# A change to a kernel

A Trainium2 kernel in raw Bass. Each change is traced through the code before it is run; then its result is given, and at the end why.

## The inputs

From the reference program:

~~~python
D_MODEL = 1024
BATCH = 1
SEQ = 256
DEPTH = 2
CHUNK = 64
Q_BLOCK = 128
N_MEM = 256
H_A = 4
DQK_A = 64
DV_A = 2 * DQK_A
H_B = 4
DH_B = 64
LEFT_CHUNKS = 8
REL_MAX = 128
H_C = 4
DH_C = 64
H_IDX = 8
D_IDX = 64
TOPK_MAX = 256
D_MIX = H_A * DV_A + H_B * DH_B + H_C * DH_C
SPLITS = (H_A * 2 * DQK_A, H_A * 2 * DQK_A, H_A * DV_A,
          H_B * DH_B, H_B * DH_B, H_B * DH_B,
          H_C * DH_C, H_C * DH_C, H_C * DH_C,
          H_IDX * D_IDX, D_IDX, H_IDX)
N_IN = sum(SPLITS)
H_X = 4
DH_X = D_MODEL // H_X
D_FF = 2816
N_EXPERTS = 8
TOP_K = 2
D_FF_E = 3584
ALPHA = (2.0 * DEPTH) ** 0.25
BETA = (8.0 * DEPTH) ** -0.25
LN_EPS = 1e-5
RMS_EPS = 1e-6
NEG_INF = -1e30
kernel_name = "hybrid_chunk_causal_diff_band_dsa_moe_encoder"
_drawn_inputs = setup_inputs
def setup_inputs(seed: int = 0) -> dict:
    key = jax.random.key(seed)
    ks = jax.random.split(key, 27)
    def nrm(k, shape, scale):
        return jax.random.normal(k, shape, jnp.float32) * scale
    n_dense = (DEPTH + 1) // 2
    n_moe = DEPTH // 2
    return {
        'x': nrm(ks[0], (BATCH, SEQ, D_MODEL), 1.0),
        'mem': nrm(ks[1], (BATCH, N_MEM, D_MODEL), 1.0),
        'w_in': nrm(ks[2], (DEPTH, D_MODEL, N_IN), D_MODEL ** -0.5),
        'lam_q1': nrm(ks[3], (DEPTH, DQK_A), 0.1),
        'lam_k1': nrm(ks[4], (DEPTH, DQK_A), 0.1),
        'lam_q2': nrm(ks[5], (DEPTH, DQK_A), 0.1),
        'lam_k2': nrm(ks[6], (DEPTH, DQK_A), 0.1),
        'diff_norm_g': 1.0 + nrm(ks[7], (DEPTH, DV_A), 0.02),
        'rel_bias': nrm(ks[8], (DEPTH, H_B, 2 * REL_MAX + 1), 0.1),
        'w_out': nrm(ks[9], (DEPTH, D_MIX, D_MODEL), D_MIX ** -0.5 * BETA),
        'ln1_g': 1.0 + nrm(ks[10], (DEPTH, D_MODEL), 0.02),
        'ln1_b': nrm(ks[11], (DEPTH, D_MODEL), 0.02),
        'xattn_wq': nrm(ks[12], (DEPTH, D_MODEL, D_MODEL), D_MODEL ** -0.5),
        'xattn_wk': nrm(ks[13], (DEPTH, D_MODEL, D_MODEL), D_MODEL ** -0.5),
        'xattn_wv': nrm(ks[14], (DEPTH, D_MODEL, D_MODEL), D_MODEL ** -0.5),
        'xattn_wo': nrm(ks[15], (DEPTH, D_MODEL, D_MODEL), D_MODEL ** -0.5 * BETA),
        'ln2_g': 1.0 + nrm(ks[16], (DEPTH, D_MODEL), 0.02),
        'ln2_b': nrm(ks[17], (DEPTH, D_MODEL), 0.02),
        'ffn_w1': nrm(ks[18], (n_dense, D_MODEL, D_FF), D_MODEL ** -0.5),
        'ffn_w3': nrm(ks[19], (n_dense, D_MODEL, D_FF), D_MODEL ** -0.5),
        'ffn_w2': nrm(ks[20], (n_dense, D_FF, D_MODEL), D_FF ** -0.5 * BETA),
        'moe_router': nrm(ks[21], (n_moe, D_MODEL, N_EXPERTS), D_MODEL ** -0.5),
        'moe_w1': nrm(ks[22], (n_moe, N_EXPERTS, D_MODEL, D_FF_E), D_MODEL ** -0.5),
        'moe_w3': nrm(ks[23], (n_moe, N_EXPERTS, D_MODEL, D_FF_E), D_MODEL ** -0.5),
        'moe_w2': nrm(ks[24], (n_moe, N_EXPERTS, D_FF_E, D_MODEL), D_FF_E ** -0.5 * BETA),
        'ln3_g': 1.0 + nrm(ks[25], (DEPTH, D_MODEL), 0.02),
        'ln3_b': nrm(ks[26], (DEPTH, D_MODEL), 0.02),
    }
def setup_inputs(seed=0):
    import zlib
    import numpy as np
    out = dict(_drawn_inputs(seed))
    spreads = {}
    factors = {'diff_norm_g': 5.533, 'rel_bias': 7.602}
    for name, (base, spread) in spreads.items():
        noise = np.random.default_rng([zlib.crc32(name.encode()), seed]).standard_normal(out[name].shape)
        drawn = base * np.exp(spread * noise) if base else spread * noise
        out[name] = __import__('jax').numpy.asarray(drawn.astype(out[name].dtype))
    for name, factor in factors.items():
        out[name] = (out[name] * factor).astype(out[name].dtype)
    return out
~~~

## The kernel

This version passes the check below. Parts that the changes do not touch are left out, as marked.

~~~python
import math
from contextlib import ExitStack
import numpy as np
import concourse.bass as bass
from concourse import mybir
P = 128
F32 = mybir.dt.float32
F32R = mybir.dt.float32r
BF16 = mybir.dt.bfloat16
I32 = mybir.dt.int32
ALU = mybir.AluOpType
ACT = mybir.ActivationFunctionType
# ... lines 13 to 28 left out
    def __init__(self, sem, per_layer, step=1):
        self.sem, self.per_layer, self.step = sem, per_layer, step
# ... lines 31 to 36 left out
        self.eng, self.sem, self.n = eng, sem, 0
# ... lines 38 to 110 left out
at = PLAN.index(("tile", "KX3", "a"))
PLANS[0] = [x for x in PLANS[0][:at] + PLANS[0][at + 1:at + 5] + PLANS[0][at:at + 1] + PLANS[0][at + 5:]]
INNER = [("ahead", "KX2", "a")]
STEPS_DONE = [(x, layer) for plan, layer in ((PLANS[0], 0), (INNER, 0), (PLANS[1], 1)) for x in plan]
TILES = [(x[1], layer + (x[0] == "ahead")) for x, layer in STEPS_DONE if x[0] in ("tile", "ahead", "sums")]
TILE_NO = {tile: i for i, tile in enumerate(TILES)}
FOUR = {"OA0": 4, "OA1": 5, "TC1": 4, "YA1": 4, "TX2": 4, "HX2": 4, "HT2": 4, "HF2": 4,
        "TC2": 5, "YB1": 5, "TX3": 5, "HX3": 5, "HT3": 5, "HF3": 5}
BANK = {}
for tile in TILES:
    if tile in (("HT2", 0), ("HT3", 0)):
        BANK[tile] = 5 if tile[0] == "HT2" else 0
    elif tile[0] in FOUR and tile not in (("HF2", 1), ("HF3", 1)):
        BANK[tile] = FOUR[tile[0]]
    else:
        BANK[tile] = 6 + sum(b >= 6 for b in BANK.values()) % 2
EARLIER = {tile: [t for t in TILES[:i] if BANK[t] == BANK[tile]][-1:] for i, tile in enumerate(TILES)}
LAST = {x[1]: "v" if x[2] == "s" else x[2] for x in PLAN + PLANS[1] if x[0] == "tile"}
TAKEN_NO = {tile: sum(LAST[t[0]] == LAST[tile[0]] for t in TILES[:i + 1]) for i, tile in enumerate(TILES)}
# ... lines 130 to 136 left out
SLOTS = 3
def through(group):
    return GROUPS.index("C0" if group == "B0" else group) + 1
def hybrid_encoder(nc, x, mem, w_in, lam_q1, lam_k1, lam_q2, lam_k2, diff_norm_g, rel_bias, w_out,
                   ln1_g, ln1_b, xattn_wq, xattn_wk, xattn_wv, xattn_wo, ln2_g, ln2_b,
                   ffn_w1, ffn_w3, ffn_w2, moe_router, moe_w1, moe_w3, moe_w2, ln3_g, ln3_b, out):
    _, SEQ, D = x.shape
    N_MEM = mem.shape[1]
    DEPTH = w_in.shape[0]
    N_IN = w_in.shape[2]
    D_FF = ffn_w1.shape[2]
    N_EXPERTS, D_FF_E = moe_w1.shape[1], moe_w1.shape[3]
    KT = D // P
    TB = SEQ // P
    ALPHA = (2.0 * DEPTH) ** 0.25
    assert (SEQ, N_MEM, D, TB, KT, DEPTH) == (256, 256, 1024, 2, 8, 2)
# ... lines 153 to 170 left out
    PAIRS = D_FF // (2 * P)
    assert PAIRS % 2 == 1 and PAIRS * 2 * P == D_FF
    FFN = len(PIECES[0])
    INSIDE = FFN + 3 * PAIRS - 1
    FFN_LAST = INSIDE + len(PIECES[1])
    BEGINS = [0, INSIDE, FFN_LAST + 1]
    PIECE_NO = {piece: begin + i for begin, part in zip(BEGINS, PIECES) for i, piece in enumerate(part)}
# ... lines 178 to 180 left out
    REFILL = {(ends(name, layer) if (name, layer) != ("KX2", 1) else name, layer): g
              for (name, layer), g in PIECE_NO.items()}
    ALL = BEGINS[2] + len(PIECES[2])
    EXTRA = (2 * SEQ - 1) // (P + 1)
    assert EXTRA == 3 and TB == 2
    with ExitStack() as ctx:
        def sb(name, shape, dt=F32):
            return ctx.enter_context(nc.sbuf_tensor(name, shape, dt))
        def sem(name):
            return ctx.enter_context(nc.semaphore(name))
        PS = ctx.enter_context(nc.psum_tensor("PS", [P, 8, 512], F32))
        floats = {}
        arena_at = 0
        for name, n in (("RAW", SLOTS * PIECE), ("SPH", SLOTS * PIECE), ("SPL", SLOTS * PIECE),
                        ("QK", M_ALL * SEQ), ("VN", TB * D), ("KX", KT * N_MEM), ("VX", TB * D),
                        ("XTH", KT * SEQ), ("XTL", KT * SEQ), ("YMH", KT * N_MEM), ("YML", KT * N_MEM),
                        ("E", 3072), ("PT", 3072), ("H", TB * D),
# ... lines 198 to 203 left out
        def over(name, shape, dt=F32, region=None, at=0):
            return nc.alloc_sbuf_tensor_at(name, shape, dt, offset=arena_base + 4 * (floats[region or name] + at))
        RAW = over("RAW", [P, SLOTS * PIECE])
        SPH = over("SPH", [P, SLOTS * PIECE], F32R)
        SPL = over("SPL", [P, SLOTS * PIECE], F32R)
        QK = over("QK", [P, M_ALL, SEQ])
        H = over("H", [P, TB, D])
        N = sb("N", [P, TB, D])
# ... lines 212 to 219 stand in the diff
        PT = over("PT", [P, 3072])
        WI = sb("WI", [P, TB, H_IDX])
        GB = sb("GB", [P, 2, D])
        gb_at = nc.sbuf_base - 4 * 2 * D
        HK = over("HK", [P, 2, H_B, P])
# ... lines 225 to 248 left out
        wi_turned = PT[:, 0:SEQ]
# ... lines 250 to 257 left out
        EV = {
            "A0": E[:, 0:1024].rearrange("p (h k) -> p h k", k=P),
            "A1": E[:, 1024:3072].rearrange("p (h k) -> p h k", k=2 * P),
            "B0": E[:, 0:512].rearrange("p (h k) -> p h k", k=P),
            "C0": E[:, 512:1024].rearrange("p (h k) -> p h k", k=P),
            "B1": E[:, 1024:2048].rearrange("p (h k) -> p h k", k=2 * P),
            "C1": E[:, 2048:3072].rearrange("p (h k) -> p h k", k=2 * P),
            "X0": E[:, 0:1024].rearrange("p (h k) -> p h k", k=2 * P),
            "X1": E[:, 1024:2048].rearrange("p (h k) -> p h k", k=2 * P),
        }
        DOT = {1: E[:, 1024:3072].rearrange("p (h k) -> p h k", k=2 * P),
               0: E[:, 0:1024].rearrange("p (h k) -> p h k", k=P)}
# ... lines 270 to 293 left out
        def tile_bank(name, layer):
            return PS[:, BANK[name, layer], :]
# ... lines 296 to 304 left out
        S3H = {"a": SPH[:, second_free], "b": over("S3bh", [P, PIECE], F32R, "E")[:]}
        S3L = {"a": SPL[:, second_free], "b": over("S3bl", [P, PIECE], F32R, "PT", 1024)[:]}
        S2H = {"a": over("S2ah", [P, PIECE], F32R, "H")[:], "b": over("S2bh", [P, PIECE], F32R, "E", PIECE)[:]}
# ... lines 308 to 311 left out
        XGH = over("XGH", [P, KT, PAIR * P], F32R, "XTH")
        XGL = over("XGL", [P, KT, PAIR * P], F32R, "XTL")
# ... lines 314 to 317 left out
        LASTH, LASTL = [over(f"LAST{x}", [P, FE], F32R, f"XT{x}")[:] for x in "HL"]
        small_at = turned_at + 2 * FE
        small = over("small", [P, 2 * FE], F32, "RAW", small_at)
        SIL, HID = small[:, 0:FE], small[:, FE:2 * FE]
        ONES = over("ONES", [P, TB, PAIR * P], F32, "RAW", PIECE)
        ONET = over("ONET", [P, PAIR, TB, P], F32R, "RAW", small_at + 2 * FE)
        YH = over("YH", [P, HALF], F32R, "RAW", small_at + 2 * FE + PAIR * TB * P)[:]
        YL = over("YL", [P, HALF], F32R, "RAW", small_at + 2 * FE + PAIR * TB * P + HALF)[:]
# ... lines 326 to 331 stand in the diff
        iota_s = sb("iota_s", [P, 2 * P])
        before = sb("before", [P, P])
        ones = sb("ones", [P, P])
        router = sb("router", [P, KT, N_EXPERTS])
        logit = over("logit", [P, TB, 16], F32, "RAW", tables_at)
        best = over("best", [P, TB, 8], F32, "RAW", tables_at + 32)
# ... lines 338 to 401 left out
        rows_done = Signal(sem("rows_done"), 2)
        acc_ready = Signal(sem("acc_ready"), 16)
        sum_done = Signal(sem("sum_done"), 12)
        var_ready = Signal(sem("var_ready"), 8)
        rstd_ready = Signal(sem("rstd_ready"), 8)
        norm_done = Signal(sem("norm_done"), 6)
# ... lines 408 to 413 stand in the diff
        ffn_lo = sem("ffn_lo")
        ffn_down = sem("ffn_down")
        ffn_first_rows = sem("ffn_first_rows")
        def by_place(name):
            return {c: sem(f"{name}_{c}") for c in "ab"}
        loaded1, loaded3, loaded2 = by_place("loaded1"), by_place("loaded3"), by_place("loaded2")
# ... lines 420 to 474 left out
        def used(eng, g):
# ... lines 476 to 482 left out
            p, part = (g - FFN + 1) // 3, (g - FFN + 1) % 3
            if g == FFN_LAST:
                eng.wait_ge(ffn_down, PAIRS)
            elif g == FFN:
                eng.wait_ge(ffn_g, 1)
            elif g == FFN + 1:
                eng.wait_ge(ffn_u, 1)
            elif part == 0:
                eng.wait_ge(ffn_g, p + 1)
            elif part == 1:
                eng.wait_ge(ffn_down, p)
            else:
                eng.wait_ge(ffn_u, p + 1)
# ... lines 496 to 509 left out
        def _(sp):
            for b in range(TB):
                sp.dma_start(N[:, b, :], x[0, b * P:(b + 1) * P, :]).then_inc(s_x, 16)
            def small_rows():
                for b in range(TB):
                    sp.dma_start(E[:, b * D:(b + 1) * D], mem[0, b * P:(b + 1) * P, :]).then_inc(s_mem, 16)
                sp.wait_ge(rows_blank, 1)
                for i, (gg, bb) in enumerate([(ln3_g, ln3_b), (ln1_g, ln1_b), (ln2_g, ln2_b)]):
                    r = i * 2 * KT
                    first, layers = (KT, 1) if i == 0 else (0, DEPTH)
                    for rows, src in ((rows_g, gg), (rows_b, bb)):
                        sp.dma_start(rows[r + first:r + 2 * KT, :],
# ... lines 522 to 525 left out
            def layer_pieces(part):
# ... lines 527 to 530 left out
                for name, layer in PIECES[part]:
# ... lines 532 to 691 left out
        def _(pe):
            mm = pe.matmul
            def turn(dst, src, n=P):
                return pe.transpose(dst, src, iden[0:n, 0:n])
            def mm3(dst, wh, wl, xh, xl, start, stop):
                mm(dst, wh, xh, start=start, stop=False)
                mm(dst, wh, xl, start=False, stop=False)
                return mm(dst, wl, xh, start=False, stop=stop)
# ... lines 700 to 723 left out
            def taken(name, layer):
                who = LAST[name]
                pe.wait_ge(tile_taken[who], TAKEN_NO[name, layer])
# ... lines 727 to 750 left out
            def fold():
                pe.wait_ge(fold_ready, 1)
                mm(PS[:, 5, 64:64 + 2 * N_EXPERTS], ones[:], folds[:], start=True, stop=True).then_inc(fold_made, 1)
# ... lines 754 to 767 left out
            def project_small(g, layer):
                bank = begin("KI", layer)
                WH, WL = [w[:, 0:KT * P].rearrange("p (t n) -> p t n", t=KT) for w in parts(g)]
# ... lines 771 to 782 left out
            def project_turned(name, g, XH, XL, layer):
                bank = begin(name, layer)
                WH, WL = [by_tiles(w) for w in parts(g)]
# ... lines 786 to 794 left out
            def rows_product(dsts, g, XH, XL):
                WH, WL = [by_tiles(w) for w in parts(g)]
# ... lines 797 to 806 left out
            def accumulate(name, layer):
# ... lines 808 to 810 left out
                WH, WL = [by_half(w) for w in parts(PIECE_NO[name, layer])]
                first = j % 2 * (KT // 2)
# ... lines 813 to 902 left out
            def scores_x(b, layer):
                if b == 0:
                    taken(ends("KX3", layer), layer)
                group_free(f"X{b}", layer)
                for h in range(H_X):
                    if b == 0:
                        taken(f"QX{h}", layer)
                    for c in range(2):
                        last = mm(score(f"X{b}", h), QK[:, 2 * h + c, b * P:(b + 1) * P], KX[:, 2 * h + c, :],
# ... lines 912 to 926 left out
            def values_a(b, layer):
# ... lines 928 to 931 left out
                for name in ["VA0", "VA1"] + halves:
                    taken(name, layer)
                for h in range(H_A):
                    for k, part in enumerate(halves):
                        last = mm(bank[:, h * P:(h + 1) * P], PTV[part][:, h, :], VN[:, k, h * P:(h + 1) * P],
                                  start=(k == 0), stop=(k == len(halves) - 1))
                ready(last)
            def values_bc(b, layer):
                bank = begin(f"OBC{b}", layer)
                for name in ["VC"] + (["TB0", "TC0"] if b == 0 else ["TB1", "TB2", "TC1", "TC2"]):
                    taken(name, layer)
                for g, off in (("B", 512), ("C", 768)):
                    halves = [f"T{g}0"] if b == 0 else [f"T{g}1", f"T{g}2"]
                    for h in range(4):
                        c = off - 512 + h * 64
                        for k, part in enumerate(halves):
                            last = mm(bank[:, c:c + 64], PTV[part][:, h, :],
# ... lines 949 to 951 left out
            def values_x(h, layer):
                if h == 0:
                    for name in ("TX2", "TX3", "VX2", "VX3"):
                        taken(name, layer)
                bank = begin(f"OX{h}", layer)
                for c in range(2):
                    for k in range(2):
                        last = mm(bank[:, c * SEQ:(c + 1) * SEQ], VX[:, k, (2 * h + c) * P:(2 * h + c + 1) * P],
# ... lines 960 to 968 left out
            def tile(name, layer):
# ... lines 970 to 982 left out
                elif kind in ("QI", "QA", "KA", "QB", "KB", "QC", "KC", "QX"):
                    project_turned(name, g, XTH, XTL, layer)
                elif kind == "VX":
                    project_rows(name, g, YMH, YML, layer)
                elif kind[0] == "V":
                    project_rows(name, g, XTH, XTL, layer)
# ... lines 989 to 1001 left out
            def body(layer):
                pe.wait_ge(ffn_hidden, layer * PAIRS)
# ... lines 1004 to 1020 left out
            def feed_forward():
                FIRST_FFN = FFN
                def up(slot, split, bank, signal, first=False):
                    pe.wait_ge(lo_done, split)
                    r = slice(slot * PIECE, (slot + 1) * PIECE)
                    WH, WL = by_tiles(SPH[:, r]), by_tiles(SPL[:, r])
                    for m in range(2):
                        c = slice(m * P, (m + 1) * P)
# ... lines 1029 to 1036 stand in the diff
                    pe.wait_ge(ffn_lo, made_)
                    r = slice(slot * PIECE, (slot + 1) * PIECE)
                    WH, WL = by_rows(SPH[:, r]), by_rows(SPL[:, r])
                    for b in range(TB):
                        for f in range(2):
                            for half in range(2):
                                c = slice(half * HALF, (half + 1) * HALF)
                                q = slice(b * P, (b + 1) * P)
                                last = mm3(PS[:, 2 * half + b, :], FHH[:, f, q], FHL[:, f, q], WH[:, f, c],
                                           WL[:, f, c], first and f == 0, final and f == 1)
                        if final and b == 0:
# ... lines 1048 to 1067 stand in the diff
            def mixture():
                pe.wait_ge(chosen_done, 1)
                mm(PS[:, 5, 0:8], before[:], chosen[:, 0, :], start=True, stop=True)
                mm(PS[:, 5, 8:16], before[:], chosen[:, 1, :], start=True, stop=False)
                mm(PS[:, 5, 8:16], ones[:], chosen[:, 0, :], start=False, stop=True).then_inc(rank_ready, 1)
                mm(PS[:, 1, 0:8], ones[:], chosen[:, 0, :], start=True, stop=False)
                mm(PS[:, 1, 0:8], ones[:], chosen[:, 1, :], start=False, stop=True).then_inc(count_ready, 1)
                pe.wait_ge(rank_done, 1)
                pe.wait_ge(rows_hi, TB)
                def gather(m, part, k, width=PAIR * P):
                    rows = HRH if part == 0 else HRL
                    if part == 0:
                        pe.wait_ge(one_done, m + 1)
                        after(pe, silu_done, k)
                    for q, bank in enumerate(GATHER_BANKS):
                        if part == 1:
                            pe.wait_ge(gather_hi, m * 4 + (q + 1))
                        for t in range(2):
                            c = slice((2 * q + t) * P, (2 * q + t + 1) * P)
                            for b in range(TB):
                                last = mm(PS[:, bank, t * 2 * P:t * 2 * P + width], rows[:, b, c], ONE[:, b, 0:width],
                                          start=(b == 0), stop=(b == 1))
                        last.then_inc(gather_ready, 1)
                def up(c, which, k, x, fresh_lo=None):
                    after(pe, (lo1 if which == 0 else lo3)[c], k + 1)
                    if c == "a":
                        after(pe, silu_done if which == 0 else hidden_done, k)
                    WH, WL = (S1H, S1L) if which == 0 else (S3H, S3L)
                    WH, WL = [w[c].rearrange("p (t n) -> p t n", t=KT // 2) for w in (WH, WL)]
                    dst = PS[:, 2 + 2 * which, :]
                    ts = range(KT // 2) if c == "a" else range(KT // 2, KT)
                    s = slice(x * P, (x + 1) * P)
                    for i, t in enumerate(ts):
                        mm(dst, XGH[:, t, s], WH[:, i, :], start=(t == 0), stop=False)
                        mm(dst, XGH[:, t, s], WL[:, i, :], start=False, stop=False)
                    if fresh_lo is not None:
                        pe.wait_ge(gather_lo, fresh_lo)
                    for i, t in enumerate(ts):
                        last = mm(dst, XGL[:, t, s], WH[:, i, :], start=False, stop=(t == KT - 1))
                    last.then_inc((g_ready if which == 0 else u_ready)[c], 1)
# ... lines 1108 to 1113 left out
                def last_down(k, n):
                    after(pe, turned_done, k + 1)
                    for half in range(2):
                        q = slice(half * HALF, (half + 1) * HALF)
                        for c in "ab":
                            if half == 0:
                                after(pe, lo2[c], k + 1)
                            WH, WL = by_rows(S1H[c]), by_rows(S1L[c])
                            for f in range(2):
                                r = slice((f if c == "a" else 2 + f) * P, (f + 1 if c == "a" else 3 + f) * P)
                                last = mm3(PS[:, half, :], LASTH[:, r], LASTL[:, r], WH[:, f, q], WL[:, f, q],
                                           False, c == "b" and f == 1)
                        last.then_inc(w2_used["ab"[half]], 1)
                def down(c, k, n, first, final, earlier=True):
                    after(pe, lo2[c], k + 1)
                    if c == "a":
                        after(pe, turned_done, k + 1)
                        if first and earlier:
                            pe.wait_ge(y_lo, n * 2)
                    WH, WL = by_rows(S2H[c]), by_rows(S2L[c])
                    for f in range(2):
                        block = f if c == "a" else 2 + f
                        r = slice(block * P, (block + 1) * P)
                        for half in range(2):
                            q = slice(half * HALF, (half + 1) * HALF)
                            last = mm3(PS[:, half, :], HTH[:, r], HTL[:, r], WH[:, f, q], WL[:, f, q],
                                       first and block == 0, final and block == 3)
                    last.then_inc(w2_used[c], 1)
                def scatter(n, m, x, i, last_step=False):
# ... lines 1143 to 1149 left out
                    for k, part in enumerate(y_parts(half, last_step)):
                        last = mm(scatter_bank(i, last_step), ONET[:, x, b, :], part, start=(k == 0), stop=(k == 1))
# ... lines 1152 to 1160 left out
                def expert(n, m, x, earlier, next_gather=None, besides=None, final=False):
# ... lines 1162 to 1166 left out
                    up("a", 0, k0, x, m * 4 + 4 if x == 0 else None)
                    if earlier:
                        turn_hidden(k0 - 1)
                    up("b", 0, k0, x)
                    up("a", 1, k0, x)
                    up("b", 1, k0, x)
# ... lines 1173 to 1176 left out
                    up("a", 0, k, x)
                    turn_hidden(k - 1)
                    up("b", 0, k, x)
# ... lines 1180 to 1182 left out
                    up("a", 1, k, x)
                    up("b", 1, k, x)
# ... lines 1185 to 1288 left out
        def _(act):
            a = nc.scalar
            act.sem_inc(silu_done, 1)
            def high(dst, src):
                return a.activation(dst, src, ACT.Copy)
            def split(g):
                act.wait_ge(raw_loaded[g % SLOTS], 16 * (g // SLOTS + 1))
                if g >= SLOTS:
                    used(act, g - SLOTS)
                if is_small(g):
                    for dst, src in zip(small_places(SPH, g), small_raw(g)):
                        last = high(dst, src)
                else:
                    last = high(cut(SPH, g), cut(RAW, g))
                last.then_inc(hi_done, 1)
            split(0)
# ... lines 1305 to 1318 left out
            def turned(kind, layer):
                def affine(k):
                    name = f"{kind}{k}"
                    act.wait_ge(tile_ready, TILE_NO[name, layer] + 1)
                    for t in range(2):
                        last = a.activation(TURN[k][:, t * SEQ:(t + 1) * SEQ],
                                            tile_bank(name, layer)[:, t * SEQ:(t + 1) * SEQ],
# ... lines 1326 to 1339 left out
            def take(name, layer):
# ... lines 1341 to 1346 left out
                a.activation(dst, src, ACT.Copy).then_inc(tile_taken["a"], 1)
            def take_high(name, layer):
                act.wait_ge(tile_ready, TILE_NO[name, layer] + 1)
                dst, _, src = split_places(name, layer)
                if name[:2] == "YA":
                    last = a.activation(dst, src, ACT.Copy, scale=gain[:, bass.ds(layer, 1)])
                else:
                    last = a.activation(dst, src, ACT.Copy)
                last.then_inc(part_hi.sem, 1)
            def exps(group, layer):
                i = GROUPS.index(group)
# ... lines 1358 to 1371 left out
            def body(layer):
                for step in PLANS[layer]:
                    kind, name = step[0], step[1]
                    piece = (f"{name}{step[2]}", layer) if kind == "acc" else (name, layer + (kind == "ahead"))
                    if piece in PIECE_NO:
                        g = PIECE_NO[piece] + SLOTS - 1
                        if g < ALL:
                            split(g)
                    if kind == "tile":
                        if name[:2] in NORM_ROW:
                            if name == "HT0" and layer == 0:
                                first_rows()
                                split(1)
# ... lines 1385 to 1407 left out
                    elif kind == "sums" and LAST[name] == "a":
                        act.wait_ge(tile_ready, TILE_NO[name, layer] + 1)
                        a.activation(TURN[int(name[2])], tile_bank(name, layer), ACT.Copy).then_inc(tile_taken["a"], 1)
            def feed_forward():
                def split_ring(slot, loads, held, uses):
                    act.wait_ge(raw_loaded[slot], loads)
                    act.wait_ge(held, uses)
# ... lines 1415 to 1443 stand in the diff
                split(BEGINS[2] + 1)
            def mixture():
                def split2(c, k, last_step=False):
                    act.wait_ge(loaded2[c], (k + 1) * 16)
                    if last_step:
# ... lines 1449 to 1464 left out
                def silu(k):
                    after(act, g_ready["b"], k + 1)
                    after(act, hidden_done, k)
                    a.activation(SIL, PS[:, 2, :], ACT.Silu).then_inc(silu_done, 1)
# ... lines 1469 to 1515 left out
                def pair(p, first=False, final=False, besides=None):
                    expert(p * PAIR, p, 0, not first)
# ... lines 1518 to 1521 left out
                for b in range(TB):
                    last = a.activation(N[:, b, :], H[:, b, :], ACT.Copy, scale=ALPHA)
                last.then_inc(total_begun, 1)
                act.wait_ge(total_begun, 1)
                pair(0, first=True)
# ... lines 1527 to 1548 left out
        def _(dve):
# ... lines 1550 to 1558 left out
            def split(g):
                dve.wait_ge(hi_done, g + 1)
                if is_small(g):
                    for dst, src, hi in zip(small_places(SPL, g), small_raw(g), small_places(SPH, g)):
                        last = low(dst, src, hi)
                else:
                    last = low(cut(SPL, g), cut(RAW, g), cut(SPH, g))
                last.then_inc(lo_done, 1)
# ... lines 1567 to 1575 left out
            def first_rows():
                for k in range(KT // 2):
                    part_hi.wait(dve, 0, PARTED.index(f"HT{k}") + 1)
# ... lines 1579 to 1583 left out
            def tables():
# ... lines 1585 to 1603 left out
                v.tensor_scalar(tail[:, P:2 * P], maskI[t8, 0:P], PT[t8, 2 * P + R - 1:2 * P + R], None,
                                ALU.add).then_inc(tail_done, 1)
# ... lines 1606 to 1617 left out
            def turned(kind, layer):
# ... lines 1619 to 1627 left out
                def split_rows(k):
                    name = f"{kind}{k}"
                    part_hi.wait(dve, layer, PARTED.index(name) + 1)
# ... lines 1631 to 1651 left out
            def take_low(name, layer):
                part_hi.wait(dve, layer, PARTED.index(name) + 1)
# ... lines 1654 to 1691 left out
            def maxima(group, layer):
# ... lines 1693 to 1699 left out
                v.tensor_scalar(nmx[:, i, 0:n], mx[:, i, 0:n], -(SCALE_X if group[0] == "X" else SCALE), None,
                                ALU.mult).then_inc(max_done.sem, 1)
# ... lines 1702 to 1718 left out
            def rows_a(b, layer):
# ... lines 1720 to 1724 left out
                v.tensor_tensor(rows, heads(tile_bank(name, layer)), r0, ALU.mult).then_inc(tile_taken["v"], 1)
# ... lines 1726 to 1752 left out
            def variance(o, b):
                o.link(v.bn_aggr(mv[:, b, :], st[:, b].rearrange("p c s -> p (c s)")))
                v.tensor_scalar(var[:, b:b + 1], mv[:, b, 1:2], LN_EPS, None, ALU.add).then_inc(var_ready.sem, 1)
# ... lines 1756 to 1759 left out
            def normalise(z, b, which, layer):
                rstd_ready.wait(dve, layer, 3 + 2 * which + b)
                v.tensor_scalar(N[:, b, :], z[:, b, :], mv[:, b, 0:1], rstd[:, b:b + 1], ALU.subtract, ALU.mult
                                ).then_inc(norm_done.sem, 1)
            def residual_sum(half, b, first, layer):
                z = H[:, b, half * HALF:(half + 1) * HALF]
                v.scalar_tensor_tensor(out=z, in0=z, scalar=ALPHA, in1=PS[:, 2 * half + b, :], op0=ALU.mult,
                                       op1=ALU.add).then_inc(sum_done.sem, 1)
            def residual_rows(o, which, layer):
                norm_done.wait(dve, layer, 2 * which + 2)
                gb_loaded.wait(dve, layer, which + 1)
                for b in range(TB):
                    o.link(v.tensor_tensor(H[:, b, :], N[:, b, :], GB[:, 0, :], ALU.mult))
                o.link(v.tensor_tensor(H[:, 0, :], H[:, 0, :], GB[:, 1, :], ALU.add))
                v.tensor_tensor(H[:, 1, :], H[:, 1, :], GB[:, 1, :], ALU.add).then_inc(resid_done.sem, 1)
# ... lines 1775 to 1785 left out
            def scaled_rows(b):
                o.link(v.scalar_tensor_tensor(out=N[:, b, :], in0=H[:, b, :], scalar=mv[:, b, 0:1], in1=GB[:, 0, :],
                                              op0=ALU.subtract, op1=ALU.mult))
# ... lines 1789 to 1792 left out
            def normalise_probs(b, layer):
# ... lines 1794 to 1796 left out
                v.tensor_tensor(EV[group], EV[group], r, ALU.mult).then_inc(probs_ready.sem, 1)
# ... lines 1798 to 1803 left out
            def body(layer):
                for step in PLANS[layer]:
                    kind, name = step[0], step[1]
                    piece = (f"{name}{step[2]}", layer) if kind == "acc" else (name, layer + (kind == "ahead"))
                    if piece in REFILL:
                        g = REFILL[piece] + SLOTS - 1
                        if g < ALL:
                            split(g)
                    if kind == "tile":
                        if name[:2] in NORM_ROW:
                            if name == "HT0" and layer == 0:
                                first_rows()
                                split(1)
# ... lines 1817 to 1861 left out
                    elif kind == "fold" and name == 0:
                        dve.wait_ge(s_router, 16)
                        for dst, columns in ((shift, LB), (router, LG)):
                            by_expert = columns[:, 5, :].rearrange("p (t u) -> p t u", u=1).to_broadcast([P, KT, N_EXPERTS])
                            o.link(v.tensor_tensor(dst[:], router[:], by_expert, ALU.mult))
                        v.tensor_reduce(folds[:, 0:N_EXPERTS], router[:].rearrange("p t e -> p e t"), AX, ALU.add)
                        v.tensor_reduce(folds[:, N_EXPERTS:], shift[:].rearrange("p t e -> p e t"), AX, ALU.add
                                        ).then_inc(fold_ready, 1)
                    elif kind == "sums":
                        if name == "HF1":
                            dve.wait_ge(fold_made, 1)
                            o.link(v.tensor_scalar(folded[:, 0:N_EXPERTS], PS[:, 5, 64:72], -1.0, None, ALU.mult))
# ... lines 1874 to 1878 left out
                            scaled_rows(1)
                    elif kind == "residual":
                        residual_rows(o, name, layer)
            def feed_forward(layer):
                o = Order(dve, order_ffn)
                def split_ring(slot, made_):
# ... lines 1885 to 1908 stand in the diff
                split(BEGINS[2])
                for b in range(TB):
                    if b == 0:
                        dve.wait_ge(ffn_first_rows, 1)
                    else:
                        dve.wait_ge(ffn_down, PAIRS)
# ... lines 1915 to 1921 left out
                split(BEGINS[2] + 1)
            def mixture(layer):
                o = Order(dve, order_moe)
                def split2(c, k, last_step=False):
                    dve.wait_ge(hi2[c], k + 1)
                    WH, WL = (S1H, S1L) if last_step else (S2H, S2L)
                    low(WL[c], R2[c][:], WH[c]).then_inc(lo2[c], 1)
                EIGHT = slice(0, N_EXPERTS)
                for b in range(TB):
                    dve.wait_ge(router_ready, b + 1)
                    o.link(v.scalar_tensor_tensor(out=gtmp[:, b, :], in0=folded[:, EIGHT], scalar=mv[:, b, 0:1],
                                                  in1=PS[:, 4 + b, EIGHT], op0=ALU.mult, op1=ALU.add))
                    rstd_ready.wait(dve, layer, 5 + b)
                    o.link(v.scalar_tensor_tensor(out=logit[:, b, EIGHT], in0=gtmp[:, b, :], scalar=rstd[:, b:b + 1],
                                                  in1=folded[:, N_EXPERTS:], op0=ALU.mult, op1=ALU.add))
# ... lines 1937 to 1946 left out
                def gates():
                    dve.wait_ge(exp2_done, 1)
                    o.link(v.tensor_scalar(gw[:, :, 2:3], gw[:, :, 1:2], 1.0, None, ALU.add))
                    o.link(v.reciprocal(gw[:, :, 2:3], gw[:, :, 2:3]))
                    o.link(v.tensor_tensor(gw[:, :, 3:4], gw[:, :, 1:2], gw[:, :, 2:3], ALU.mult))
                    for b in range(TB):
                        o.link(v.tensor_tensor(gate[:, b, :], chosen[:, b, :], gtmp[:, b, :], ALU.subtract))
                        o.link(v.tensor_scalar(gtmp[:, b, :], gtmp[:, b, :], gw[:, b, 2:3], None, ALU.mult))
                        o.link(v.scalar_tensor_tensor(out=gate[:, b, :], in0=gate[:, b, :], scalar=gw[:, b, 3:4],
                                                      in1=gtmp[:, b, :], op0=ALU.mult, op1=ALU.add))
                for b in range(TB):
                    v.scalar_tensor_tensor(out=H[:, b, :], in0=N[:, b, :], scalar=rstd[:, b:b + 1], in1=GB[:, 1, :],
                                           op0=ALU.mult, op1=ALU.add).then_inc(rows_ready, 1)
# ... lines 1960 to 1963 left out
                def list_full():
                    o.link(v.tensor_reduce(full[:, 3:4], ctmp[:], AX, ALU.add))
                    o.link(v.tensor_scalar(ctmp[:], ctmp[:], -64.0, 64.0, ALU.mult, ALU.add))
                    o.link(v.tensor_tensor(cand[:], ctmp[:], iota_s[0:1, EIGHT], ALU.add))
                    for j in range(EXTRA):
                        o.link(v.tensor_reduce(full[:, j:j + 1], cand[:], AX, ALU.min))
                        o.link(v.tensor_scalar(ctmp[:], cand[:], full[:, j:j + 1], 64.0, ALU.is_equal, ALU.mult))
                        o.link(v.tensor_tensor(cand[:], cand[:], ctmp[:], ALU.add))
# ... lines 1972 to 1975 left out
                def one_rows(m, experts, base):
                    after(dve, gather_ready, m * 8)
                    after(dve, onet_ready, m)
                    for x, e in enumerate(experts):
                        for b in range(TB):
                            last = v.tensor_scalar(ONE[:, b, x * P:(x + 1) * P], iota_s[:, base:base + P],
                                                   pick(rank, e, b), pick(chosen, e, b), ALU.is_equal, ALU.mult)
# ... lines 1983 to 1988 left out
                def hidden(k):
# ... lines 1990 to 1992 left out
                    v.tensor_tensor(HID, SIL, PS[:, 4, :], ALU.mult).then_inc(hidden_done, 1)
# ... lines 1994 to 1997 left out
                def add_rows(e, n, i, last_step=False):
# ... lines 1999 to 2001 left out
                    v.scalar_tensor_tensor(out=z, in0=scatter_bank(i, last_step), scalar=pick(gate, e, b), in1=z,
                                           op0=ALU.mult, op1=ALU.add).then_inc(scatter_done, 1)
# ... lines 2004 to 2093 left out
                for b in range(TB):
                    rstd_ready.wait(dve, layer, 7 + b)
                    v.scalar_tensor_tensor(out=H[:, b, :], in0=H[:, b, :], scalar=rstd[:, b:b + 1],
                                           in1=GB[:, 1, :], op0=ALU.mult, op1=ALU.add).then_inc(out_ready, 1)
# ... lines 2098 to 2121 left out
~~~

## The check

Each version is built for the chip and then run in the instruction-level simulator with its race detector on. The run must end, and the outputs must be finite and agree with the reference within bounds. A version can fail by a data race, a semaphore race, a deadlock, NaN or inf, wrong values, a read of memory that it has not written, or a refusal by the build. The simulator fills memory that was never written with NaN and refuses most reads of bytes that still belong to an earlier tile.

## Change 1, to the kernel above

~~~diff
--- before.py
+++ after.py
@@ -212,8 +212,8 @@
         VN = over("VN", [P, TB, D])
         KX = over("KX", [P, KT, N_MEM])
         VX = over("VX", [P, TB, D])
-        XTH = over("XTH", [P, KT, SEQ], F32R)
-        XTL = over("XTL", [P, KT, SEQ], F32R)
+        XT = over("XT", [P, 2, KT, SEQ], F32R, "XTH")
+        XTH, XTL = XT[:, 0], XT[:, 1]
         YMH = over("YMH", [P, KT, N_MEM], F32R)
         YML = over("YML", [P, KT, N_MEM], F32R)
         E = over("E", [P, 3072])
@@ -326,6 +326,10 @@
         assert small_at + 2560 == SLOTS * PIECE
         tables_at = small_at + 1536
         FSIL = E[:, 0:512]
+        FG = E[:, 2048:2560].rearrange("p (m t) -> p m t", m=2)
+        FU = E[:, 2560:3072].rearrange("p (m t) -> p m t", m=2)
+        def ffn_parts(bank):
+            return [PS[:, bank:bank + 2, part * SEQ:(part + 1) * SEQ] for part in range(2)]
         FHID = E[:, 512:1024]
         FHH = over("FHH", [P, 2, SEQ], F32R, "E", 1024)
         FHL = over("FHL", [P, 2, SEQ], F32R, "E", 1536)
@@ -408,6 +412,9 @@
         resid_done = Signal(sem("resid_done"), 3)
         ffn_g = sem("ffn_g")
         ffn_silu = sem("ffn_silu")
+        ffn_gate = sem("ffn_gate")
+        ffn_up = sem("ffn_up")
+        ffn_half = sem("ffn_half")
         ffn_u = sem("ffn_u")
         ffn_hidden = sem("ffn_hidden")
         ffn_hi = sem("ffn_hi")
@@ -1029,8 +1036,10 @@
                         for t in range(KT):
                             if first and m == 0:
                                 fresh(8, t, 0)
-                            last = mm3(PS[:, bank, m * SEQ:(m + 1) * SEQ], WH[:, t, c], WL[:, t, c],
-                                       XTH[:, t, :], XTL[:, t, :], t == 0, t == KT - 1)
+                            mm(PS[:, bank + m, :].rearrange("p (k s) -> p k s", k=2), WH[:, t, c],
+                               XT[:, :, t, :], start=(t == 0), stop=False)
+                            last = mm(PS[:, bank + m, 0:SEQ], WL[:, t, c], XTH[:, t, :], start=False,
+                                      stop=(t == KT - 1))
                     last.then_inc(signal, 1)
                 def down(slot, split, made_, first=False, final=False):
                     pe.wait_ge(lo_done, split)
@@ -1048,20 +1057,25 @@
                             last.then_inc(ffn_first_rows, 1)
                     last.then_inc(ffn_down, 1)
                 taken("HF2", 0)
+                for bank in (6, 7):
+                    taken(*[t for t in TILES[:TILES.index(("KX2", 1))] if BANK[t] == bank][-1])
                 g = FIRST_FFN
                 up(g % SLOTS, g + 1, 4, ffn_g, first=True)
-                up((g + 1) % SLOTS, g + 2, 5, ffn_u)
-                pe.wait_ge(ffn_silu, 1)
+                up((g + 1) % SLOTS, g + 2, 6, ffn_u)
+                pe.wait_ge(ffn_gate, 1)
                 up((g + 2) % SLOTS, g + 3, 4, ffn_g)
                 down((g + 3) % SLOTS, g + 4, 1, first=True)
-                pe.wait_ge(ffn_hidden, 1)
-                up((g + 4) % SLOTS, g + 5, 5, ffn_u)
+                pe.wait_ge(ffn_up, 1)
+                up((g + 4) % SLOTS, g + 5, 6, ffn_u)
                 with pe.Fori(2, PAIRS) as p:
-                    pe.wait_ge(ffn_silu, p)
+                    pe.wait_ge(ffn_gate, p)
                     up((g + 2) % SLOTS, p * 3 + g, 4, ffn_g)
                     down((g + 3) % SLOTS, p * 3 + (g + 1), p)
-                    pe.wait_ge(ffn_hidden, p)
-                    up((g + 4) % SLOTS, p * 3 + (g + 2), 5, ffn_u)
+                    pe.wait_ge(ffn_up, p)
+                    up((g + 4) % SLOTS, p * 3 + (g + 2), 6, ffn_u)
+                pe.wait_ge(ffn_gate, PAIRS)
+                if BANK["KX2", 1] > 5:
+                    pe.wait_ge(ffn_up, PAIRS)
                 tile("KX2", 1)
                 g = FFN_LAST
                 down(g % SLOTS, g + 1, PAIRS, final=True)
@@ -1415,29 +1429,43 @@
                     r = slice(slot * PIECE, (slot + 1) * PIECE)
                     high(SPH[:, r], RAW[:, r]).then_inc(hi_done, 1)
                 def silu(p):
+                    act.wait_ge(ffn_gate, p + 1)
+                    act.wait_ge(ffn_hidden, p)
+                    a.activation(FSIL, FG.rearrange("p m t -> p (m t)"), ACT.Silu).then_inc(ffn_silu, 1)
+                def gate_half(p):
                     act.wait_ge(ffn_g, p + 1)
+                    act.wait_ge(ffn_silu, p)
+                    a.activation(FG, ffn_parts(4)[1], ACT.Copy).then_inc(ffn_half, 1)
+                def up_half(p):
+                    act.wait_ge(ffn_u, p + 1)
                     act.wait_ge(ffn_hidden, p)
-                    a.activation(FSIL, PS[:, 4, :], ACT.Silu).then_inc(ffn_silu, 1)
+                    a.activation(FU, ffn_parts(6)[1], ACT.Copy).then_inc(ffn_half, 1)
                 def split_hidden(p):
                     act.wait_ge(ffn_hidden, p + 1)
                     act.wait_ge(ffn_down, p)
                     high(FHH[:].rearrange("p f t -> p (f t)"), FHID).then_inc(ffn_hi, 1)
                 g = FFN
                 split(g + 2)
+                gate_half(0)
+                split(g + 3)
                 silu(0)
-                split(g + 3)
+                up_half(0)
                 split_hidden(0)
                 split(g + 4)
                 first = [16 * ((g + 2 + i) // SLOTS + 1) for i in range(3)]
                 with act.Fori(1, PAIRS - 1) as p:
+                    gate_half(p)
+                    split_ring((g + 2) % SLOTS, p * 16 + first[0], ffn_g, p + 1)
                     silu(p)
-                    split_ring((g + 2) % SLOTS, p * 16 + first[0], ffn_g, p + 1)
                     split_ring((g + 3) % SLOTS, p * 16 + first[1], ffn_down, p)
+                    up_half(p)
                     split_hidden(p)
                     split_ring((g + 4) % SLOTS, p * 16 + first[2], ffn_u, p + 1)
+                gate_half(PAIRS - 1)
+                split(INSIDE)
                 silu(PAIRS - 1)
-                split(INSIDE)
                 split(FFN_LAST)
+                up_half(PAIRS - 1)
                 split_hidden(PAIRS - 1)
                 split(BEGINS[2])
                 take("KX2", 1)
@@ -1885,24 +1913,34 @@
                     dve.wait_ge(hi_done, made_)
                     r = slice(slot * PIECE, (slot + 1) * PIECE)
                     low(SPL[:, r], RAW[:, r], SPH[:, r]).then_inc(lo_done, 1)
+                def gate_sum(p):
+                    first, second = ffn_parts(4)
+                    dve.wait_ge(ffn_half, p * 2 + 1)
+                    v.tensor_tensor(FG, FG, first, ALU.add).then_inc(ffn_gate, 1)
                 def hidden(p):
+                    first, second = ffn_parts(6)
+                    dve.wait_ge(ffn_half, p * 2 + 2)
+                    v.tensor_tensor(FU, FU, first, ALU.add).then_inc(ffn_up, 1)
+                    dve.wait_ge(ffn_up, p + 1)
                     dve.wait_ge(ffn_silu, p + 1)
-                    dve.wait_ge(ffn_u, p + 1)
                     dve.wait_ge(ffn_lo, p)
-                    v.tensor_tensor(FHID, FSIL, PS[:, 5, :], ALU.mult).then_inc(ffn_hidden, 1)
+                    v.tensor_tensor(FHID, FSIL, FU.rearrange("p m t -> p (m t)"), ALU.mult).then_inc(ffn_hidden, 1)
                     dve.wait_ge(ffn_hi, p + 1)
                     low(FHL[:].rearrange("p f t -> p (f t)"), FHID, FHH[:].rearrange("p f t -> p (f t)")
                         ).then_inc(ffn_lo, 1)
                 g = FFN
+                gate_sum(0)
                 split(g + 2)
                 split(g + 3)
                 hidden(0)
                 split(g + 4)
                 with dve.Fori(1, PAIRS - 1) as p:
+                    gate_sum(p)
                     split_ring((g + 2) % SLOTS, p * 3 + (g + 3))
                     split_ring((g + 3) % SLOTS, p * 3 + (g + 4))
                     hidden(p)
                     split_ring((g + 4) % SLOTS, p * 3 + (g + 5))
+                gate_sum(PAIRS - 1)
                 split(INSIDE)
                 split(FFN_LAST)
                 hidden(PAIRS - 1)
~~~

### Trace

1. The hunks, in order.
- `XTH`, `XTL` become halves of one tensor `XT`, [P, 2, 8, 256] F32R, at region "XTH".
- New views `FG` = `E[:, 2048:2560]`, `FU` = `E[:, 2560:3072]`; `ffn_parts(bank)` gives columns 0:256 and 256:512 of banks `bank`, `bank+1`.
- New semaphores `ffn_gate`, `ffn_up`, `ffn_half`.
- TensorE `up`: two matmuls per t into bank `bank + m` replace `mm3`.
- TensorE order: gate in banks 4/5, up in banks 6/7; new `taken` waits; waits move to `ffn_gate`, `ffn_up`; two waits before `tile("KX2", 1)`.
- ScalarE: `gate_half`, `up_half`; `silu` reads `FG`.
- VectorE: `gate_sum`; `hidden` sums `FU` first.

2. `XT`. The arena lists `("XTH", KT * SEQ), ("XTL", KT * SEQ)` side by side, 2048 floats each; `XT` spans 4096 floats, so `XT[:, 1]` lands on region XTL if regions are packed; the loop body (lines 198 to 203) is left out. Printed writers use the names `XTH`/`XTL`, now views of `XT`, so the feed-forward reads the tensor that was written. `XGH`, `XGL`, `LASTH`, `LASTL` name regions by string and keep their addresses.

3. The matmuls. `XT[:, :, t, :]` is [128, 2, 256], the later step 2048 elements along the partition; 512 columns out, one bank. Columns 0:256 get WH·XH, 256:512 get WH·XL; the second matmul adds WL·XH to 0:256. `start=(t == 0)` is on the 512-wide matmul, which clears and then sets the bits of all its columns, so the 256-wide one accumulates. m = 0 and m = 1 use different banks, so neither start clears the other. Part 0 plus part 1 gives the three products of `mm3`, laid out (m t) as before. Both operands are F32R, as in `mm3`. The products summed are unchanged.

4. New operands. `a.activation(FG, ffn_parts(4)[1], ...)` reads [P, 2, 256] fp32 over two banks, step 512. The Trainium skill (SBUF — State Buffer) records ScalarE and VectorE fp32 PSUM reads with a 2 KiB later step landing in the next bank of the same partition, the intended place. `tensor_tensor(FG, FG, first)` has one PSUM input. `FG`, `FU` are first written by ScalarE through `E`, before VectorE reads them; `FSIL` 0:512, `FHID` 512:1024, `FHH` 1024:1536, `FHL` 1536:2048 do not overlap them.

5. Counts. PAIRS = 2816/256 = 11. ScalarE issues `gate_half(0)`, `up_half(0)`, then p = 1..9, then 10: `ffn_half` reaches 2p+1 and 2p+2. Can a wait be met by the wrong increment? One engine increments it, and the Trainium skill (PSUM — Partial Sum Buffer) gives ScalarE's queue as strict FIFO. Beyond that, `up_half(p)` follows `silu(p)`, which waits `ffn_gate >= p+1`, itself behind increment 2p+1; `gate_half(p+1)` follows `split_hidden(p)`, behind `ffn_hidden >= p+1`. Each value has one source: 1, 2; 11, 12 at p = 5; 21, 22 at p = 10.

6. Banks 4/5. TensorE writes gate p after `ffn_gate >= p`; ScalarE reads after `ffn_g >= p+1`; VectorE reads after `ffn_half >= 2p+1`, so the two readers never overlap. Gate 1 waits 1, gate 5 waits 5, gate 10 waits 10. For gate 0: `taken("HF2", 0)` covers bank 4, but bank 5 is now written by gate 0 (m = 1). Its last tile is `HF3`; `fresh(8, 6, 0)` runs during m = 0, before any bank 5 write, and waits for the last `XT` slice, the source being turned tile 3. The body of `fresh` is left out.

7. Banks 6/7. First use waits on `taken` of the last tile in each bank before `("KX2", 1)`. Later: `ffn_up >= 1` before up 1, `>= p` in the loop. `ffn_up` rises after VectorE's read, which follows ScalarE's read by `ffn_half >= 2p+2`. `("KX2", 1)` is not in `FOUR`, so its bank is 6 or 7 and `pe.wait_ge(ffn_up, 11)` is emitted. After the loop `ffn_gate >= 11` frees banks 4/5.

8. SBUF hazards. `FG`: `gate_half(p)` waits `ffn_silu >= p`, so `silu(p-1)` has finished reading; `silu(p)` waits `ffn_gate >= p+1`. `FU`: `up_half(p)` waits `ffn_hidden >= p`; the same-engine read after the add is closed by `dve.wait_ge(ffn_up, p + 1)`. `FSIL`: `ffn_hidden >= p` kept. The removed `dve.wait_ge(ffn_u, p + 1)` is implied through `up_half`. Earlier users of `E[:, 2048:3072]` (`EV` "A1", "C1", `DOT[1]`) feed attention results that `XT` depends on, and `gate_half(0)` waits `ffn_g >= 1`. Later users come after `ffn_down >= 11`, behind `ffn_lo >= 11` and `hidden(10)`.

9. Deadlock, first trip. ScalarE `split(g+2)` waits on `used(g-1)`, a pre-FFN piece. `gate_half(0)` needs gate 0, which needs `lo_done >= g+1`, made earlier. VectorE `gate_sum(0)` now precedes `split(g+2)`; gate 0 does not need g+2. `split(g+3)` needs `ffn_g >= 1`. `up_half(0)` needs `lo_done >= g+2`, also earlier. `hidden(0)` needs `silu(0)`, `up_half(0)`; `split_hidden(0)` follows. Gate 1 needs g+3 and `ffn_gate >= 1`; down 0 needs g+4 and `ffn_lo >= 1`; up 1 needs g+5, made right after `hidden(0)`. All are met.

10. Middle trip, p = 5. ScalarE: `gate_half(5)` needs `ffn_g >= 6`; ring g+2 the same; `silu(5)` needs `gate_sum(5)`, first in VectorE's trip; ring g+3 needs `ffn_down >= 5` (down 4, needing `lo_done >= g+16` from trip 4's second ring and `ffn_lo >= 5`); `up_half(5)` needs up 5, needing g+17 from trip 4's last ring and `ffn_up >= 5`. VectorE's rings wait g+18, g+19, both issued by ScalarE before `up_half(5)`. No cycle.

11. Tail. INSIDE = g+32; `used(g+29)`: p = 10, part 0, `ffn_g >= 11`. `split(FFN_LAST)` on ScalarE precedes `up_half(10)`; with one piece in `PIECES[1]`, FFN_LAST = g+33, `used(g+30)` is `ffn_down >= 10`, met in TensorE's loop. Then `up_half(10)`, `hidden(10)`, `ffn_up` = 11, and `KX2` starts. `split(BEGINS[2])` uses g+31: `ffn_u >= 11`. The length of `PIECES[1]` is set in lines left out; a longer list would make `used` wait on the `KX2` tile and close a cycle through `ffn_up`, but `INNER` holds a single step.

12. Weighing. No printed line shows a fault. Open points rest on omitted lines: `fresh` before bank 5, `PIECES[1]`, arena packing; a race is the likeliest of them, a build refusal of the two-level F32R moving operand next. The riskiest new access is TensorE rewriting banks 6/7 for `KX2`, closed by `pe.wait_ge(ffn_up, PAIRS)`. The version should pass.

Verdict before the run: it passes the check (chance of passing: 77 in 100).

### Result

The version passed the check. It also gave the right result on a Trainium2 chip.

## Why change 1 passed

A near version read memory that it had not written, or went out of bounds:

~~~text
RuntimeError: Attempt to read data for sbuf tensor XT_94 (id: 76) accessed memory that's potentially conflicting with
  - XTH_57 (line 205, 
~~~

From that version to this one (the hunks that bear on the fault; 4 others are left out):

~~~diff
--- before.py
+++ after.py
@@ -213,6 +213,6 @@
         KX = over("KX", [P, KT, N_MEM])
         VX = over("VX", [P, TB, D])
-        XTH = over("XTH", [P, KT, SEQ], F32R)
-        XTL = over("XTL", [P, KT, SEQ], F32R)
+        XT = over("XT", [P, 2, KT, SEQ], F32R, "XTH")
+        XTH, XTL = XT[:, 0], XT[:, 1]
         YMH = over("YMH", [P, KT, N_MEM], F32R)
         YML = over("YML", [P, KT, N_MEM], F32R)
@@ -329,7 +329,6 @@
         FG = E[:, 2048:2560].rearrange("p (m t) -> p m t", m=2)
         FU = E[:, 2560:3072].rearrange("p (m t) -> p m t", m=2)
-        XT = over("XT", [P, 2, KT, SEQ], F32R, "XTH")
         def ffn_parts(bank):
-            return [PS[:, bank:bank + 3:2, part * SEQ:(part + 1) * SEQ] for part in range(2)]
+            return [PS[:, bank:bank + 2, part * SEQ:(part + 1) * SEQ] for part in range(2)]
         FHID = E[:, 512:1024]
         FHH = over("FHH", [P, 2, SEQ], F32R, "E", 1024)
@@ -1038,7 +1037,8 @@
                             if first and m == 0:
                                 fresh(8, t, 0)
-                            mm(PS[:, bank + 2 * m, 0:SEQ], WL[:, t, c], XTH[:, t, :], start=(t == 0), stop=False)
-                            last = mm(PS[:, bank + 2 * m, :].rearrange("p (k s) -> p k s", k=2), WH[:, t, c],
-                                      XT[:, :, t, :], start=False, stop=(t == KT - 1))
+                            mm(PS[:, bank + m, :].rearrange("p (k s) -> p k s", k=2), WH[:, t, c],
+                               XT[:, :, t, :], start=(t == 0), stop=False)
+                            last = mm(PS[:, bank + m, 0:SEQ], WL[:, t, c], XTH[:, t, :], start=False,
+                                      stop=(t == KT - 1))
                     last.then_inc(signal, 1)
                 def down(slot, split, made_, first=False, final=False):
~~~

The weakest place was the new moving operand `XT[:, :, t, :]`, which reads the high and low halves in one 512-column matmul. The deciding rule comes from the check and the message: the simulator refuses most reads, under one tensor, of bytes last written under another tensor laid over them.

The near version kept `XTH = over("XTH", [P, KT, SEQ], F32R)` and `XTL` as tensors of their own and added `XT = over("XT", [P, 2, KT, SEQ], F32R, "XTH")` on top. Nothing in the printed code writes `XT`, so its first half belonged to `XTH` and its second half to `XTL`. The message, as far as it is shown, names `XT_94` against `XTH_57`. The read is likely the first matmul on `XT[:, :, t, :]`, the only printed read of `XT`.

`XTH, XTL = XT[:, 0], XT[:, 1]` closes this: both names are now views of one tensor of 2 × 8 × 256 = 4096 floats, so writes and reads share it. The overlay `FHH` on `E` is safe for the same reason: `high(FHH[:]...)` writes it under its own name before it is read.

The address of `XT` is the same in both versions, so the near version's refusal is likely the simulator's alone; no run of it on a chip is shown.

The trace in hindsight. The forecast was right. Step 2 decided it: `XTH` and `XTL` became views of `XT`. One claim there is false: "Printed writers use the names `XTH`/`XTL`". No printed line writes them by those names; the printed uses of the names are TensorE reads, and the lines where the writers get their views are left out. The counts of steps 5, 10 and 11 recompute correctly. One side claim of step 11 is false as worded: with two pieces in `PIECES[1]`, `split(FFN_LAST)` would call `used(g+31)`, which waits on `ffn_u >= 11` and not on the `KX2` tile; `used` reaches INSIDE = g+32 only with three pieces. Steps 2 (arena packing), 6 (`fresh` before bank 5), 8 (other users of `E`) and 11 (`PIECES[1]`) rested on left-out lines. The race-detected pass and the right result on the chip settle these for the runs made, and the build accepted the F32R operand. Step 12 ranked banks 6/7 riskiest; the near version failed on the `XT` overlay.

To carry over. When a change adds a tensor with `over` to read two neighbouring regions as one operand, check that the writers reach those bytes through that same tensor, for instance by making the old names views of it: the simulator refuses most reads of bytes last written under another tensor.
